# A change to a kernel

A Trainium2 kernel in raw Bass. Each change is traced through the code before it is run; then its result is given, and at the end why.

## The inputs

From the reference program:

~~~python
D_MODEL = 1024
BATCH = 1
SEQ = 256
DEPTH = 2
N_A = DEPTH // 2
N_B = DEPTH - N_A
CONV_W = 3
HEAD_DIM = 64
N_HEADS = D_MODEL // HEAD_DIM
N_KV_HEADS = 4
GROUP = N_HEADS // N_KV_HEADS
WINDOW = 128
BLOCK = 128
ROT_DIM = HEAD_DIM // 4
ROPE_THETA = 500000.0
D_FF = ((8 * D_MODEL // 3 + 255) // 256) * 256
EPS = 1e-6
NEG = -1e30
DEPTH_2 = 1
MLA_HEADS = 8
Q_LORA_RANK = 256
KV_LORA_RANK = 128
QK_NOPE_DIM = 64
QK_ROPE_DIM = 32
V_HEAD_DIM = 64
MLA_SCALE = (QK_NOPE_DIM + QK_ROPE_DIM) ** -0.5
Q_BLOCK = 128
RET_HEADS = 8
RET_HEAD_DIM = 64
RET_CHUNK = 128
D_MIX = MLA_HEADS * V_HEAD_DIM + RET_HEADS * RET_HEAD_DIM
D_FF_2 = 2816
ROPE_THETA_2 = 10000.0
IN_SIZES = (Q_LORA_RANK, KV_LORA_RANK, QK_ROPE_DIM,
            RET_HEADS * RET_HEAD_DIM, RET_HEADS * RET_HEAD_DIM,
            RET_HEADS * RET_HEAD_DIM, RET_HEADS * RET_HEAD_DIM)
D_IN = sum(IN_SIZES)
SPLIT_POINTS = tuple(int(s) for s in np.cumsum(IN_SIZES)[:-1])
_drawn_inputs = setup_inputs
def setup_inputs(seed=0):
    out = dict(first_inputs(seed))
    for name, value in second_inputs(seed + 1).items():
        if name != "x":
            out[name + "_2"] = value
    return out
def setup_inputs(seed=0):
    import zlib
    import numpy as np
    out = dict(_drawn_inputs(seed))
    spreads = {}
    factors = {'b_sinks': 4.022,
     'ffn1_norm_2': 8.0,
     'mix_norm_2': 7.213,
     'q_norm_2': 8.0,
     'kv_norm_2': 8.0,
     'ffn2_norm_2': 23.341}
    for name, (base, spread) in spreads.items():
        noise = np.random.default_rng([zlib.crc32(name.encode()), seed]).standard_normal(out[name].shape)
        drawn = base * np.exp(spread * noise) if base else spread * noise
        out[name] = __import__('jax').numpy.asarray(drawn.astype(out[name].dtype))
    for name, factor in factors.items():
        out[name] = (out[name] * factor).astype(out[name].dtype)
    return out
~~~

## The kernel

This version passes the check below. Parts that the changes do not touch are left out, as marked.

~~~python
import math
from contextlib import ExitStack
import numpy as np
import concourse.bass as bass
from concourse import mybir
F32 = mybir.dt.float32
F32R = mybir.dt.float32r
BF16 = mybir.dt.bfloat16
I32 = mybir.dt.int32
ALU = mybir.AluOpType
ACT = mybir.ActivationFunctionType
AX = mybir.AxisListType
P = 128
D = 1024
# ... lines 15 to 18 left out
HEADS, KV_HEADS, HD = 16, 4, 64
# ... lines 20 to 26 left out
CHUNK = 1024
RING = 12
# ... lines 29 to 42 left out
MIX = Phase(True, 0, -FIRST, 0)
# ... lines 44 to 54 left out
B_INDEX, C_INDEX, LAST = 2, 5, 7
# ... lines 56 to 75 left out
STAGES = ((0, 2), (2, 4), (4, 8))
# ... lines 77 to 82 left out
def columns(n, p):
    t, a, first, count, _ = heads_of(n)
    return slice(8 * a + 4 * p + first, 8 * a + 4 * p + first + count)
# ... lines 86 to 104 left out
    for half in range(2):
# ... lines 106 to 110 left out
def split(step, c):
    step("high", c)
    step("low", c)
def refill(step, freed, n=None):
    for _ in range(len(freed) if n is None else min(n, len(freed))):
# ... lines 116 to 144 left out
def walk_first_block(step):
# ... lines 146 to 151 left out
    split(step, 0)
    step("norm", 0)
    step("high", 1)
# ... lines 155 to 157 left out
    split(step, 2)
    step("T", 0, 0, 0)
    split(step, 3)
    step("Y", 0, 0, 0)
    step("high", 4)
    step("low_half", 4, 0)
def walk_second_block(step):
    step("G", 0, 1, 0)
    step("low_half", 4, 1)
    step("high", 5)
    step("low_half", 5, 0)
    step("low_half", 5, 1)
    split(step, 6)
    step("D", 0, 0, 0)
    step("T", 0, 1, 0)
    split(step, 7)
    step("norm", 1)
    step("Y", 0, 1, 0)
def walk_third_block(step):
# ... lines 177 to 181 left out
    step("high", 8)
    step("T", 1, 0, 0)
    step("Y", 0, 2, 0)
    step("high", 9)
    step("Y", 1, 0, 0)
    step("low", 8)
    step("G", 1, 1, 0)
    step("low", 9)
    step("D", 1, 0, 0)
    split(step, 10)
    split(step, 11)
# ... lines 193 to 215 left out
def walk_ffn_end(ph, step, freed):
# ... lines 217 to 224 left out
    if ph is not FFN1:
        step("spread", 0, following, 1)
    step("high", g + RING)
    step("G", 1, last, 0)
    if ph is FFN1:
        step("spread", 0, following, 1)
    else:
        step("low", g + RING)
        step("high", g + RING + 1)
# ... lines 234 to 237 left out
    step("low", g + RING if ph is FFN1 else g + RING + 1)
    step("rest", 0, following, 0)
    freed += [*range(g + (1 if ph is FFN1 else 2), g + ph.cg), *range(ph.d_chunk(last - 1), ph.d_chunk(last - 1) + ph.kd)]
# ... lines 241 to 247 left out
def walk_opening(ph, step, freed):
    behind = [freed.pop(0) + RING for _ in range(4)]
    for c in behind[:3]:
        step("high", c)
    if ph is FFN4:
        for c in behind[:3]:
            step("low", c)
    elif ph is FFN3:
        walk_join(step, 1, ph.index - 1)
    if ph is FFN2:
# ... lines 258 to 260 left out
    if ph is not FFN4:
        step("low", behind[0])
        step("low", behind[1])
    step("squares", 1, ph.index)
    step("T", 0, 0, 0)
    if ph is not FFN4:
        step("low", behind[2])
    step("high", behind[3])
    step("gain", 1, ph.index, 0)
    step("low", behind[3])
# ... lines 271 to 274 left out
    if ph is not FFN4:
        step("reload", ph.index - 1)
    walk_ffn_second(ph, 1, 0, step, freed)
def walk_ffn_step(ph, s, shift, step, freed, open_end=None):
# ... lines 279 to 310 left out
def walk_ffn(eng, ph, step, trips, freed, open_end=None):
    per = RING // (ph.cg + ph.kd)
# ... lines 313 to 322 left out
    if ph is FFN4:
# ... lines 324 to 331 left out
def walk_attention(step, freed):
# ... lines 333 to 345 left out
    step("high", behind_join[0])
    step("second", 0, 0)
    step("high", behind_join[1])
# ... lines 349 to 351 left out
    step("high", behind_join[2])
    step("join", 1, FFN1.index, 1)
    step("second_low", 0, 1)
    for c in behind_join:
        step("low", c)
# ... lines 357 to 463 left out
def walk_latent(step, freed):
# ... lines 465 to 516 left out
    step("high", behind_maxima)
    projects(3, 0, range(2, 4))
    step("MS", 0)
    step("low", behind_maxima)
# ... lines 521 to 628 left out
def build(nc, x_in, opening_in, stream, consts_in, table_in, pos_in, posts_in, out):
    with ExitStack() as ctx:
        def sem(name):
            return ctx.enter_context(nc.semaphore(name))
        def rows2(name):
            return [sem(f"{name}{t}") for t in range(2)]
        at = [(nc.sbuf_base + 63) // 64 * 64]
        def place(name, shape, dt, offset=None):
            size = int(np.prod(shape[1:])) * (2 if dt == BF16 else 4)
            if offset is None:
                offset = at[0]
                at[0] += (size + 63) // 64 * 64
            assert offset + size <= nc.sbuf_usable_end, (name, offset + size)
            return nc.alloc_sbuf_tensor_at(name, shape, dt, offset=offset)
        raw = place("raw", [P, RAW * CHUNK], F32)
        w_high_at = at[0]
        w_high = place("w_high", [P, RING * CHUNK], F32R)
        w_low = place("w_low", [P, RING * CHUNK], F32R)
        xTh = [place(f"xTh{t}", [P, KT, P], F32R) for t in range(2)]
        xt_at = at[0]
# ... lines 649 to 665 left out
        at[0] += (w_high_at - at[0]) % 512
        actT_at = at[0]
# ... lines 668 to 671 left out
        union = at[0]
# ... lines 673 to 682 left out
        at[0] = union
# ... lines 684 to 691 left out
        xF = [place(f"xF{t}", [P, D], F32, union + 38 * 1024 + 4 * D * t) for t in range(2)]
        end_aTh = place("end_aTh", [P, 2, P], F32R, union + 34 * 1024)
        end_aTl = place("end_aTl", [P, 2, P], F32R, union + 35 * 1024)
        rtmp = [place(f"rtmp{i}", [P, 12, ROT_HALF], F32, actT_at + 384 * i) for i in range(4)]
        at[0] = union
        mqT = place("mqT", [QK, MLA_HEADS, SEQ], F32)
        rqT = place("rqT", [P, 4, SEQ], F32, union)
        rkT = place("rkT", [P, 4, SEQ], F32, union + 4 * SEQ * 4)
        mkT_at = at[0]
        mkT = place("mkT", [QK, MLA_HEADS, SEQ], F32)
        lat_at = at[0]
        lat = [place(f"lat{t}", [P, LATENT], F32) for t in range(2)]
        at[0] = lat_at + 4 * P * 8
        mq_at = at[0]
        mq = place("mq", [P, MLA_HEADS, QK], F32)
        mk = place("mk", [P, MLA_HEADS, QK], F32)
        mv_at = at[0]
        mv = [place(f"mv{t}", [P, 512], F32) for t in range(2)]
        sq = [place(f"sq{i}", [P, 512], F32, mv_at + 2048 * i) for i in range(2)]
        roS = place("roS", [P, 4, SEQ], F32, lat_at)
# ... lines 712 to 714 left out
        p_at = at[0]
        mp = [place(f"mp{i}", [P, 2, SEQ], F32) for i in range(2)]
        latf = place("latf", [P, 3, P], F32, p_at)
        mpT_at = at[0]
        mpT = [place(f"mpT{i}", [P, 4 * P], F32) for i in range(2)]
        sd = [place(f"sd{i}", [P, 2, 2, SEQ], F32, p_at + i * 4096) for i in range(2)]
        yo = [place(f"yo{t}", [P, 512], F32, p_at + 2048 * t) for t in range(2)]
        ttmp = [place(f"ttmp{i}", [P, 8, RHALF], F32, (p_at + 2048, p_at + 3072, mpT_at + 2048, mpT_at + 3072)[i]) for i in range(4)]
        late_ttmp = [place(f"late_ttmp{i}", [P, 8, RHALF], F32, lat_at + 1024 * i) for i in range(4)]
        dm_at = [mq_at + 1536 * i for i in range(4)] + [mkT_at + 1536 * i for i in range(4)]
# ... lines 725 to 750 left out
        pD = [ctx.enter_context(nc.psum_tensor(f"pD{t}", [P, D], F32)) for t in range(2)]
# ... lines 752 to 755 left out
        w_high_done = sem("w_high_done")
        w_split = sem("w_split")
# ... lines 758 to 803 left out
        def slot(c):
            return c % RING * CHUNK
        def split_count(c, shift=0):
            return c + 1 + shift * RING
        def split_done(eng, c, shift=0):
            eng.wait_ge(w_split, split_count(c, shift))
        def raw_of(c):
            if RAW <= c < RAW + EARLY:
                return early[:, (c - RAW) * CHUNK:(c - RAW + 1) * CHUNK]
            return raw[:, c % RAW * CHUNK:(c % RAW + 1) * CHUNK]
        def x_number(p, second=0):
            return p + second + (1 if p > B_INDEX else 0)
        def x_made(eng, t, number, halves=(0, 1)):
            for half in halves:
                eng.wait_ge((xT_left, xT_right)[half][t], number + 1)
        def freed_by(ph, b, out_part):
            return ph.d_chunk(b) + ph.kd if out_part else ph.g_chunk(b) + ph.cg
        def beside(ph, t, b):
            return ph in (FFN2, FFN3, FFN4) and t == 0 and b == 1
        def turned_in_product(ph, t, b):
            return ph in ((FFN2, FFN3, FFN4) if t == 0 else (FFN1, FFN2, FFN3)) and turned_by_pe(ph, t, b)
        def turned_h(t, p, half):
            if t == 1 and p == FFN3.index:
                return pD[1][:, 512 * half:512 * half + 512]
            return (pG, pT)[half][t][:]
        def act_parts(ph, t, b):
            return (end_aTh, end_aTl) if t and turned_in_product(ph, t, b) else (aTh[t], aTl[t])
        def gate_bank(ph, t, b):
            if beside(ph, t, b):
                return pG[1][:]
            return pD[t][:, 512:D] if ph.mixer and b == 0 else pG[t][:]
        def turned_by_pe(ph, t, b):
            return b == (ph.nb - 1 if t else 0)
        def network(ph):
            return (FFN1, FFN2, FFN3, FFN4).index(ph)
        def turned_act(ph, t, b):
            if turned_by_pe(ph, t, b):
                return pT[t][:, 0:256].rearrange("p (k a r) -> p k a r", k=2, a=4)
            return aF[t][:].rearrange("p (a k r) -> p k a r", a=4, k=2)
        def moved_block(ph, t, b, shift):
            return network(ph) * (ph.nb - 1) + b + t + shift * (RING // (ph.cg + ph.kd))
        def stage_gained(i, t):
            end = STAGES[i][1]
            if end % 4 == 0:
                return hg_ready[t], end // 4
            return x_gained, 2 * sum(b % 4 > 0 for a, b in STAGES[:i]) + t + 1
        def x_count(i):
            return 3 + i + (1 if i < 3 else 2)
        def branch_done(eng, t, k, half):
            if half == 0:
                eng.wait_ge(d_half[t], k + 1)
            elif t == 0:
                eng.wait_ge(d_done0, k + 1)
            else:
                eng.wait_ge(w_freed, [FFN1.first_chunk, B_FIRST, FFN2.first_chunk, FFN3.first_chunk,
                                      C_FIRST, FFN4.first_chunk, N_CHUNKS][k])
        def turned_bank(n, p):
            return pT[p][:] if n == SETS - 1 else pD[(0, 1, 0, 1, 1)[n]][:, 512 * p:512 * p + 512]
        def pv_bank(t, a):
            return pG[t][:] if a else pD[t][:, 0:512]
        def unit(x, n, p, extra):
            count, keys = heads_of(n)[3:]
            wide = P * keys + 1
            return x[p][:, 0:count * wide].rearrange("p (x k) -> p x k", x=count)[:, :, 0:wide - 1 + extra]
        def proj_done(eng, j, t):
            if t == 0:
                eng.wait_ge(proj_done0, j + 1)
            else:
                eng.wait_ge(w_freed, B_FIRST + 4 * (j + 1))
        def x_product(eng, i, t):
            if t == 0:
                eng.wait_ge(proj_done0, x_count(i))
            else:
                eng.wait_ge(w_freed, C_X[i] + 4)
        def x_bank(i, t):
            return pG[0][:] if (i, t) == (1, 0) else pD[t][:, 0:512]
        block = ctx.enter_context(nc.Block())
        @block.sync
        def _(sp):
            def start(ph):
                def load_opening(i):
                    a, b = STAGES[i]
                    begin = P * a * (2 * P + MIX.cols)
                    middle = begin + P * (b - a) * 2 * P
                    end = P * b * (2 * P + MIX.cols)
                    sp.dma_start(xt[:, 2 * P * a:2 * P * b],
                                 opening_in[begin:middle].rearrange("(p n) -> p n", p=P)).then_inc(xt_loaded[i], 16)
                    sp.dma_start(first_w[:, MIX.cols * a:MIX.cols * b],
                                 opening_in[middle:end].rearrange("(p n) -> p n", p=P)).then_inc(first_loaded[i], 16)
                def load_raw(c):
                    sp.dma_start(raw[:, c * CHUNK:(c + 1) * CHUNK], stream[c]).then_inc(w_loaded[c], 16)
                def load_h(t):
                    sp.dma_start(h[t][:], x_in[P * t:P * (t + 1), :]).then_inc(h_loaded[t], 16)
                for i in range(len(STAGES)):
                    load_opening(i)
                load_raw(0)
                load_h(0)
                load_raw(1)
                sp.dma_start(consts[:, C_ID:C_FEATS], consts_in[:, C_ID:C_FEATS]).then_inc(ident_loaded, 16)
                load_raw(2)
                load_raw(3)
                for i in range(EARLY):
                    sp.dma_start(raw_of(RAW + i), stream[RAW + i]).then_inc(early_loaded[i], 16)
                load_h(1)
            def load_behind(c, shift):
                if c >= RAW and c < RAW + EARLY:
                    return
                n = c + (RAW + EARLY if c < RAW else RAW)
                if n >= N_CHUNKS:
                    return
                split_done(sp, c, shift)
                if c in HALVED and isinstance(shift, int) and shift == 0:
                    sp.wait_ge(half_low, HALVED.index(c) + 1)
                src = stream[n] if isinstance(shift, int) else stream[bass.ds(shift * RING + n, 1)].rearrange("o p n -> p (o n)")
                sp.dma_start(raw_of(n), src).then_inc(w_loaded[n % RAW], 16)
            def low(c, ph):
                load_behind(c, 0)
            def low_half(c, half, ph):
                if half:
                    load_behind(c, 0)
            def refill(first, n, shift, ph):
                for c in range(first + RING, first + RING + n):
                    if c < N_CHUNKS:
                        load_behind(c, shift)
            def V(t, b, shift, ph):
                sp.wait_ge(aB_ready[t], moved_block(ph, t, b, shift))
                for a in range(4):
                    sp.dma_start(aF[t][:, 64 * a:64 * a + 64], aB[t][32 * a:32 * a + 32, :]).then_inc(aF_moved[t], 16)
            def spread(t, p, half, ph):
                sp.wait_ge(hB_ready, MOVED.index((t, p, half)) + 1)
                first = 512 * half
                for a in range(2):
                    sp.dma_start(xF[t][:, first + 128 * a:first + 128 * a + 128],
                                 hg[t][32 * a:32 * a + 32, first:first + 512]).then_inc(hF_moved[half], 16)
            def finish(ph):
                sp.wait_ge(out_by_pool, 1)
                sp.dma_start(out[0:P, 0:512], hg[0][:, 0:512]).then_inc(out_stored, 16)
                sp.wait_ge(out_by_act, 1)
                sp.dma_start(out[0:P, 512:D], hg[0][:, 512:D]).then_inc(out_stored, 16)
                for quarter in (2, 3):
                    sp.wait_ge(out_by_dve, quarter - 1)
                    sp.dma_start(out[P:2 * P, 256 * quarter:256 * quarter + 256], hg[1][:, 256 * quarter:256 * quarter + 256]).then_inc(out_stored, 16)
                sp.wait_ge(out_stored, 80)
            steps = dict(start=start, low=low, low_half=low_half, R=refill, V=V, spread=spread, finish=finish)
            walk(sp, lambda name, *a, ph=None: steps[name](*a, ph) if name in steps else None)
        @block.gpsimd
        def _(pool):
# ... lines 951 to 1001 left out
            def low_right(t, high, low, number):
                pool.wait_ge(xh_ready[t], 2 * number + 2)
                pool.tensor_tensor(low[t][:, 4:8, :].rearrange("p k r -> p (k r)"), hg[t][:, 512:1024],
                                   high[t][:, 4:8, :].rearrange("p k r -> p (k r)").bitcast(F32),
# ... lines 1006 to 1045 left out
            def rope(t, part, ph):
# ... lines 1047 to 1050 left out
                qk = qkv[t][:, (1024 if part else 256):(1536 if part else 1024)].rearrange("p (a f) -> p a f", f=HD)
# ... lines 1052 to 1075 left out
            def VC(t, ph):
                pool.wait_ge(vm_ready, t + 1)
                pool.wait_ge(mn_ready, 4 * t + 3)
                z = rv[t][:].rearrange("p (a f) -> p a f", f=HD)
                pool.tensor_tensor(z, z, gn[t][:, 0, :].unsqueeze(2).broadcast_to([P, RET_HEADS, HD]), ALU.subtract).then_inc(vc_ready, 1)
# ... lines 1081 to 1087 left out
            def finish(ph):
# ... lines 1089 to 1091 left out
                for half in range(2):
                    pool.wait_ge(h_ready[0], 2 * FFN4.index + half + 1)
                    weighted(0, slice(512 * half, 512 * half + 512)).then_inc(end_weights, 1)
# ... lines 1095 to 1107 left out
        def _(sc):
            def split_high(c, static, shift):
# ... lines 1110 to 1116 left out
                sc.activation(w_high[:, slot(static):slot(static) + CHUNK], raw_of(static), ACT.Copy).then_inc(w_high_done, 1)
# ... lines 1118 to 1128 left out
            def high(c, ph):
                split_high(c, c, 0)
            def square(t, p, half):
# ... lines 1132 to 1135 left out
                cols = slice(512 * half, 512 * half + 512)
                sc.activation(junk[t][:, cols], h[t][:, cols], ACT.Square, scale=D ** -0.5,
                              accum_out=ss[t][:, half:half + 1]).then_inc(ss_ready[t], 1)
            def high_part(t, high, n, half):
                sc.wait_ge(hg_ready[t], n + half + 1)
                sc.activation(high[t][:, 4 * half:4 * half + 4, :].rearrange("p k r -> p (k r)"),
                              hg[t][:, 512 * half:512 * half + 512], ACT.Copy).then_inc(xh_ready[t], 1)
            def high_parts(t, high, n):
                for half in range(2):
                    high_part(t, high, n, half)
# ... lines 1146 to 1164 left out
            def finish(ph):
                left, right, third, fourth = slice(0, 512), slice(512, 1024), slice(512, 768), slice(768, 1024)
# ... lines 1167 to 1182 left out
            def weigh(t, k, half, ph):
                if k < POST_NORMS:
                    branch_done(sc, t, k, half)
                    cols = slice(512 * half, 512 * half + 512)
                    sc.activation(junk[t][:, cols], pD[t][:, cols], ACT.Square, scale=D ** -0.5,
# ... lines 1188 to 1204 left out
            def T(t, b, shift, ph):
# ... lines 1206 to 1226 left out
                if ph is FFN1 and t == 1 and b == 1:
# ... lines 1228 to 1233 left out
            def proj(j, t, c, ph):
                if c == 3:
# ... lines 1236 to 1238 left out
                    src = pG[t][:] if j == 2 else pD[t][:, 512 * j:512 * j + 512]
                    sc.activation(qkv[t][:, 512 * j:512 * j + 512], src, ACT.Copy, scale=rr[t]).then_inc(qkv_ready[t], 1)
            def QKT(t, part, ph):
                if part == 0:
                    sc.wait_ge(qkT_psum[t], 1)
                    sc.activation(kT[:, :, P * t:P * (t + 1)], pD[t][:, 0:256].rearrange("p (a r) -> p a r", a=2),
# ... lines 1245 to 1341 left out
            def gate_r(t, ph):
                x_product(sc, 4, t)
                sc.wait_ge(rT_psum, 2 * t + 2)
                sc.activation(rqk[t][:, 512:1024], pD[t][:, 0:512], ACT.Copy, scale=rr[t]).then_inc(rgate, 1)
# ... lines 1346 to 1349 left out
            def MAT(t, ph):
                x_product(sc, 4, t)
                sc.wait_ge(mpv_done, 4 * (t + 1))
                sc.activation(xTh[t][:, 0:4, :].rearrange("p k r -> p (k r)"), pD[t][:, 512:1024], ACT.Copy).then_inc(cath_ready[t], 1)
# ... lines 1354 to 1362 left out
            steps = dict(start=start, exp_table=exp_table, silu_table=silu_table, high=high, R=refill, turn=turn, parts=parts, squares=squares, gain=gain, norm=norm, second=second, finish=finish,
# ... lines 1364 to 1366 left out
        def _(ve):
# ... lines 1368 to 1373 left out
            def split_low(c, static):
                ve.wait_ge(w_high_done, c + 1)
                ve.tensor_tensor(w_low[:, slot(static):slot(static) + CHUNK], raw_of(static),
                                 w_high[:, slot(static):slot(static) + CHUNK].bitcast(F32), ALU.subtract).then_inc(w_split, 1)
# ... lines 1378 to 1386 left out
            def low(c, ph):
                split_low(c, c)
            def low_half(c, half, ph):
                ve.wait_ge(w_high_done, c + 1)
                cols = slice(slot(c) + 512 * half, slot(c) + 512 * half + 512)
                ve.tensor_tensor(w_low[:, cols], raw_of(c)[:, 512 * half:512 * half + 512],
                                  w_high[:, cols].bitcast(F32), ALU.subtract).then_inc(half_low if half else w_split, 1)
            def gained_stage(t, a, b):
                cols = slice(P * a, P * b)
# ... lines 1396 to 1403 left out
            def gained_spread(t, p, col, half):
                ve.wait_ge(hF_moved[half], 32 * moves_until(t, p, half))
                ve.wait_ge(hF_sent[half], 32 * moves_until(t, p, half))
                cols = slice(512 * half, 512 * half + 512)
# ... lines 1408 to 1416 left out
            def low_left(t, high, low, number):
                ve.wait_ge(xh_ready[t], 2 * number + 1)
                ve.tensor_tensor(low[t][:, 0:4, :].rearrange("p k r -> p (k r)"), hg[t][:, 0:512],
                                 high[t][:, 0:4, :].rearrange("p k r -> p (k r)").bitcast(F32),
# ... lines 1421 to 1433 left out
            def spread(t, p, half, ph):
                cols = slice(512 * half, 512 * half + 512)
# ... lines 1436 to 1457 left out
            def finish(ph):
                k = FFN4.index
                left, right, third, fourth = slice(0, 512), slice(512, 1024), slice(512, 768), slice(768, 1024)
# ... lines 1461 to 1463 left out
                for half, cols in enumerate((left, right)):
                    branch_done(ve, 0, k, half)
                    added(0, cols, pD[0][:, cols]).then_inc(h_ready[0], 1)
# ... lines 1467 to 1469 left out
                added(1, left, pD[1][:, left]).then_inc(h_ready[1], 1)
                ve.wait_ge(d_quarter, 1)
                added(1, right, pD[1][:, right]).then_inc(h_ready[1], 1)
# ... lines 1473 to 1486 left out
            def tail(t, k, ph):
                if k < POST_NORMS:
                    ve.wait_ge(post_loaded, 16 * (k + 1))
                    for half in range(2):
                        cols = slice(512 * half, 512 * half + 512)
                        ve.wait_ge(pss_ready[t], 2 * k + half + 1)
                        chain(ve.tensor_tensor(hg[t][:, cols], pD[t][:, cols], post[:, cols], ALU.mult))
            def join(t, k, half, ph):
                cols = slice(512 * half, 512 * half + 512)
# ... lines 1496 to 1501 left out
                branch, factor = (hg, prr[t]) if k < POST_NORMS else (pD, 1.0 if k == C_INDEX else 0.5)
# ... lines 1503 to 1519 left out
            def T(t, b, shift, ph):
# ... lines 1521 to 1532 left out
                else:
                    ve.wait_ge(ah_ready[t], n)
                    high, low = act_parts(ph, t, b)
                    ve.tensor_tensor(low[:].rearrange("p k (a r) -> p k a r", a=4), turned_act(ph, t, b),
                                     high[:].rearrange("p k (a r) -> p k a r", a=4).bitcast(F32), ALU.subtract).then_inc(aT_ready[t], 1)
# ... lines 1538 to 1540 left out
            def rope(t, part, ph):
# ... lines 1542 to 1544 left out
                qk = qkv[t][:, 256:1024].rearrange("p (a f) -> p a f", f=HD)
# ... lines 1546 to 1552 left out
            def QKT(t, part, ph):
                ve.wait_ge(qkT_psum[t], 2 + part)
                src = pG[t][:] if part else pD[t][:, 512:1024]
                ve.tensor_copy(qT[t][:, 4 * part:4 * part + 4, :].rearrange("p a r -> p (a r)"), src).then_inc(kqT_dve[t], 1)
            def S(n, ph):
                t, _, _, count, keys = heads_of(n)
                ve.wait_ge(s_done, n + 1)
                for p in range(2):
# ... lines 1561 to 1563 left out
                    for x in range(count):
                        chain(ve.tensor_tensor_reduce(unit(sm, n, p, 0)[:, x, :], pT[p][:, P * keys * x:P * keys * (x + 1)],
                                                      mask[:, P * (1 - t):SEQ], HD ** -0.5, NEG, ALU.add, ALU.max,
# ... lines 1567 to 1583 left out
            def LAT(t, ph):
                ve.wait_ge(latT_psum, t + 1)
                g = feats[:, GAIN_LAT:GAIN_LAT + 3].unsqueeze(2).broadcast_to([P, 3, P])
                ve.tensor_tensor(latf[:], pD[t][:, 512:896].rearrange("p (k r) -> p k r", k=3), g, ALU.mult).then_inc(latf_ready, 1)
                ve.wait_ge(lath_ready, t + 1)
                ve.tensor_tensor(latTl[:], latf[:], latTh[:].bitcast(F32), ALU.subtract).then_inc(latT_ready, 1)
            def RROPE(t, part, ph):
# ... lines 1591 to 1593 left out
                z = rqk[t][:, 512 * part:512 * part + 512].rearrange("p (a f) -> p a f", f=HD)
                co, si = (x[:, t, :].unsqueeze(1).broadcast_to([P, 8, RHALF]) for x in (cos2, sin2))
                x1, x2 = z[:, :, 0:RHALF], z[:, :, RHALF:HD]
# ... lines 1597 to 1602 left out
            def RSUM(ph):
                z = rqk[1][:, 512:1024].rearrange("p (a f) -> p a f", f=HD)
                sums(z[:, :, 0:RHALF], z[:, :, RHALF:HD], [x[:] for x in late_ttmp]).then_inc(rrope_done[1], 1)
# ... lines 1606 to 1656 left out
            def VC(t, ph):
                ve.wait_ge(x_out[t], 4)
                chain(ve.tensor_reduce(gn[t][:, 0, :], rv[t][:].rearrange("p (a f) -> p a f", f=HD), AX.X, ALU.add))
                joined()
                ve.tensor_scalar(gn[t][:, 0, :], gn[t][:, 0, :], 1.0 / HD, None, ALU.mult).then_inc(vm_ready, 1)
# ... lines 1662 to 1664 left out
            def RM(i, ph):
                ve.wait_ge(rs_psum, i + 1)
                if i == 0:
                    ve.wait_ge(mpT_psum, 8)
                if i == 1:
                    ve.wait_ge(mpv_done, 8)
                if i >= 2:
                    ve.wait_ge(rpv_done, i - 1)
                ve.wait_ge(dm_ready, 2 * i + 2)
                for jt in range(2):
                    for x in range(2):
                        ve.scalar_tensor_tensor(sd[i % 2][:, x, jt, :], pG[x][:, SEQ * jt:SEQ * (jt + 1)], HD ** -0.5,
                                                dm[2 * i + x][:, P * (1 - jt):P * (3 - jt)], ALU.mult, ALU.mult).then_inc(sd_ready, 1)
            def GNvar(part, ph):
                ve.wait_ge(var_psum, part + 1)
                ve.tensor_scalar(gn[part][:, 2, :], pT[0][:, 8 * part:8 * part + 8], EPS, None, ALU.add).then_inc(gn_var, 1)
            def GNout(part, ph):
                gated = rqk_both[:, :, 512 + 256 * part:768 + 256 * part].rearrange("p t (a f) -> p t a f", f=HD)
                r = gn[part][:, 3, :].rearrange("p (t a) -> p t a", t=2).unsqueeze(3).broadcast_to([P, 2, 4, HD])
                ve.wait_ge(silu_ready, 1)
                ve.wait_ge(gn_r, part + 1)
                ve.tensor_tensor(gated, gated, r, ALU.mult).then_inc(gs_ready, 1)
            def RY(t, ph):
                ve.wait_ge(catT_psum, t + 1)
                ve.wait_ge(ros_ready, 2)
                ve.tensor_tensor(yo[t][:].rearrange("p (i r) -> p i r", i=4), roS[:, :, P * t:P * (t + 1)],
                                 pG[t][:].rearrange("p (i r) -> p i r", i=4), ALU.mult).then_inc(yo_ready, 1)
            def MAT(t, ph):
                ve.wait_ge(cath_ready[t], 1)
                ve.tensor_tensor(xTl[t][:, 0:4, :].rearrange("p k r -> p (k r)"), pD[t][:, 512:1024],
                                 xTh[t][:, 0:4, :].rearrange("p k r -> p (k r)").bitcast(F32), ALU.subtract).then_inc(catT_ready[t], 1)
            def RL(t, ph):
                ve.wait_ge(cath_ready[t], 2)
                ve.tensor_tensor(xTl[t][:, 4:8, :].rearrange("p k r -> p (k r)"), yo[t][:],
                                 xTh[t][:, 4:8, :].rearrange("p k r -> p (k r)").bitcast(F32), ALU.subtract).then_inc(catT_ready[t], 1)
            steps = dict(start=start, low=low, R=refill, opening=opening, low_half=low_half, turn=turn, parts=parts, second=second, second_low=second_low, spread=spread, gain=gain, rest=rest, finish=finish, tail=tail, join=join, G=G, V=V, T=T, Y=Y,
                         rope=rope, QKT=QKT, S=S, N=N, AT=AT, LAT=LAT, KPE=KPE, U=U, RROPE=RROPE, RSUM=RSUM, MT=MT, MS=MS, MN=MN, VC=VC, RT=RT, RM=RM, GNvar=GNvar, GNout=GNout,
                         MAT=MAT, RY=RY, RL=RL)
            walk(ve, lambda name, *a, ph=None: steps[name](*a, ph) if name in steps else None)
        @block.tensor
        def _(pe):
            def three_passes(dst, ah, al, where, n, start, stop, low_ready=None, split=None, half=None):
                hi, lo = w_high[:, where:where + n], w_low[:, where:where + n]
                if split is not None:
                    pe.wait_ge(w_high_done, split)
                pe.matmul(dst, ah, hi, start=start, stop=False)
                if split is None and half is None:
                    pe.matmul(dst, ah, lo, start=False, stop=False)
                if low_ready:
                    pe.wait_ge(*low_ready)
                if split is None and half is None:
                    return pe.matmul(dst, al, hi, start=False, stop=stop)
                pe.matmul(dst, al, hi, start=False, stop=False)
                if split is not None:
                    pe.wait_ge(w_split, split)
                if half is not None:
                    pe.wait_ge(half_low, half)
                return pe.matmul(dst, ah, lo, start=False, stop=stop)
            def chunk_passes(pieces, low_ready=None, split=None):
                if split is not None:
                    pe.wait_ge(w_high_done, split)
                for dst, ah, al, where, n, start, stop in pieces:
                    pe.matmul(dst, ah, w_high[:, where:where + n], start=start, stop=False)
                if low_ready:
                    pe.wait_ge(*low_ready)
                for dst, ah, al, where, n, start, stop in pieces:
                    pe.matmul(dst, al, w_high[:, where:where + n], start=False, stop=False)
                if split is not None:
                    pe.wait_ge(w_split, split)
                for dst, ah, al, where, n, start, stop in pieces:
                    mm = pe.matmul(dst, ah, w_low[:, where:where + n], start=False, stop=stop)
                return mm
            def high_made(t, number, half):
                pe.wait_ge(xh_ready[t], 2 * number + half + 1)
                return (xT_left, xT_right)[half][t], number + 1
            def turned(dst, src):
                return pe.transpose(dst, src, ident)
            def start(ph):
                pe.wait_ge(warm_ready, 1)
                for _ in range(WARM_UPS):
                    pe.matmul(pD[1][:, 0:512], warm[:, 0:P], warm[:], start=True, stop=True)
            def first(ph):
                for i, (a, b) in enumerate(STAGES):
                    pe.wait_ge(first_loaded[i], 16)
                    for kt in range(a, b):
                        for t in range(2):
                            if kt == a:
                                pe.wait_ge(*stage_gained(i, t))
                            mm = pe.matmul(gate_bank(MIX, t, 0)[:, 0:MIX.cols], hg[t][:, kt * P:(kt + 1) * P],
                                           first_w[:, kt * MIX.cols:(kt + 1) * MIX.cols], start=kt == 0, stop=kt == KT - 1)
                            if kt == KT - 1:
                                mm.then_inc(first_done1 if t else g_done0, 1)
                pe.wait_ge(ident_loaded, 16)
            def turn(t, p, ph):
                if p == 0:
                    return
                for kt in range(KT):
                    if (t, p, kt // 4) in MOVED:
                        continue
                    if kt % 4 == 0:
                        pe.wait_ge(h_ready[t], 2 * (p - 1) + kt // 4 + 1)
                    mm = turned(turned_h(t, p, kt // 4)[:, kt % 4 * P:(kt % 4 + 1) * P], h[t][:, kt * P:(kt + 1) * P])
                    if kt % 4 == 3:
                        mm.then_inc(hT_psum[t], 1)
            def G(t, b, shift, ph):
                if ph.mixer and b == 0:
                    return
                c0 = ph.g_chunk(b)
                have = 0
                elsewhere = beside(ph, t, b)
                if b and not ph.mixer and not elsewhere:
                    pe.wait_ge(act_ready[t], ph.first_block + b + shift * (RING // (ph.cg + ph.kd)))
                if t == 1 and b == 0 and beside(ph, 0, 1):
                    pe.wait_ge(act_ready[0], ph.first_block + 2)
                if not ph.mixer:
                    for i in range(ph.cg):
                        low_ready = None
                        if b == 0 and i % 2 == 0:
                            low_ready = high_made(t, x_number(ph.index), i // 2)
                        if elsewhere and 2 * i == FIRST_TURN:
                            turn_act(0, 0, ph)
                        c = c0 + i
                        mm = chunk_passes([(gate_bank(ph, t, b)[:, 0:512], xTh[t][:, kt, :], xTl[t][:, kt, :], slot(c) + 512 * (kt % 2), 512,
                                               kt == 0, kt == KT - 1) for kt in (2 * i, 2 * i + 1)],
                                          low_ready, split_count(c, shift) if t == 0 else None)
                        if t == 1:
                            mm.then_inc(w_freed, 1)
                    if t == 0:
                        mm.then_inc(g_done0, 1)
                    return
                for kt in range(KT):
                    low_ready = None
                    if b == (1 if ph.mixer else 0) and kt % 4 == 0:
                        low_ready = high_made(t, x_number(ph.index), kt // 4)
                    if ph.mixer and b == 1 and kt == TURN_IN_PRODUCT[t]:
                        turn_gated(t, 0, ph)
                    half = split = None
                    if ph.mixer and t == 0:
                        half = next((i + 1 for i, c in enumerate(HALVED)
                                     if kt * ph.cols <= (c - c0) * CHUNK + 512 < (kt + 1) * ph.cols), None)
                    need = ((kt + 1) * ph.cols - 1) // CHUNK + 1
                    if need > have and t == 0:
                        split = split_count(c0 + need - 1, shift)
                    mm = three_passes(gate_bank(ph, t, b)[:, 0:ph.cols], xTh[t][:, kt, :], xTl[t][:, kt, :], slot(c0 + kt * ph.cols // CHUNK) + kt * ph.cols % CHUNK, ph.cols,
                                      kt == 0, kt == KT - 1, low_ready, split, half)
                    have = need
                    if t == 1 and (kt + 1) * ph.cols // CHUNK > kt * ph.cols // CHUNK:
                        mm.then_inc(w_freed, 1)
                    if t == 0 and kt == KT - 1:
                        mm.then_inc(g_done0, 1)
            def turn_act(t, b, ph):
                pe.wait_ge(act_ready[t], ph.first_block + b + 1)
                turned(pT[t][:, 0:P], act[t][:, 0:P])
                turned(pT[t][:, P:2 * P], act[t][:, P:2 * P]).then_inc(actT_psum[t], 1)
            def turn_gated(t, b, ph):
                pe.wait_ge(act_ready[t], ph.first_block + b + 1)
                turned(pT[t][:, 0:P], gate[t][:, 0:P])
                turned(pT[t][:, P:2 * P], act[t][:, 0:P]).then_inc(actT_psum[t], 1)
            def T(t, b, shift, ph):
                if ph.mixer:
                    if b:
                        turn_gated(t, b, ph)
                elif turned_by_pe(ph, t, b) and not turned_in_product(ph, t, b):
                    turn_act(t, b, ph)
            def Dn(t, b, shift, ph):
                n = ph.first_block + b + 1 + shift * (RING // (ph.cg + ph.kd))
                pe.wait_ge(ah_ready[t], n)
                low_ready = aT_ready[t], n
                last = b == ph.nb - 1
                high, low = act_parts(ph, t, b)
                if not last:
                    for k in range(ph.kd):
                        c = ph.d_chunk(b) + k
                        if b == ph.nb - 2 and k == 1 and turned_in_product(ph, 1, b + 1) and t == 1:
                            turn_act(1, b + 1, ph)
                        mm = chunk_passes([(pD[t][:, 512 * half:512 * half + 512], high[:, k, :], low[:, k, :], slot(c) + 512 * half, 512,
                                               b == 0 and k == 0, False) for half in range(2)],
                                          low_ready, split_count(c, shift) if t == 0 else None)
                        low_ready = None
                        if t == 1:
                            mm.then_inc(w_freed, 1)
                    return
                order = [(k, half) for half in range(2) for k in range(ph.kd)]
                ends = ph is FFN4 and t == 1
                for k, half in order[:2] if ends else order:
                    c = ph.d_chunk(b) + k
                    if t == 0 and half == 0:
                        split_done(pe, c, shift)
                    mm = three_passes(pD[t][:, 512 * half:512 * half + 512], high[:, k, :], low[:, k, :],
                                      slot(c) + 512 * half, 512, False, k == ph.kd - 1, low_ready)
                    low_ready = None
                    if t == 1 and half == 1:
                        mm.then_inc(w_freed, 1)
                    elif k == ph.kd - 1:
                        mm.then_inc(d_done0 if half else d_half[t], 1)
                for quarter in (2, 3) if ends else ():
                    dst = pT[0][:, 0:256] if quarter == 3 else pD[1][:, 512:768]
                    for k in range(ph.kd):
                        mm = three_passes(dst, high[:, k, :], low[:, k, :], slot(ph.d_chunk(b) + k) + 256 * quarter, 256,
                                          quarter == 3 and k == 0, k == ph.kd - 1)
                        if quarter == 3:
                            mm.then_inc(w_freed, 1)
                        elif k == ph.kd - 1:
                            mm.then_inc(d_quarter, 1)
            def proj(j, t, c, ph):
                dst = pG[t][:] if j == 2 else pD[t][:, 512 * j:512 * j + 512]
                high, low = (x2h, x2l) if j else (xTh, xTl)
                low_ready = None
                if j == 2 and c == 0:
                    x_made(pe, t, x_number(B_INDEX, 1))
                elif j < 2 and c % 2 == 0:
                    low_ready = high_made(t, x_number(B_INDEX, j), c // 2)
                w = B_FIRST + 4 * j + c
                mm = chunk_passes([(dst, high[t][:, kt, :], low[t][:, kt, :], slot(w) + 512 * (kt % 2), 512, kt == 0, kt == KT - 1)
                                      for kt in (2 * c, 2 * c + 1)], low_ready, split_count(w) if t == 0 else None)
                if t == 1:
                    mm.then_inc(w_freed, 1)
                elif c == 3:
                    mm.then_inc(proj_done0, 1)
            def QKT(t, part, ph):
                pe.wait_ge(rope_done, 2 * (2 * part + t + 1))
                if part == 0:
                    for i in range(2):
                        mm = turned(pD[t][:, P * i:P * (i + 1)], qkv[t][:, 256 + P * i:256 + P * (i + 1)])
                    mm.then_inc(qkT_psum[t], 1)
                for i in range(4):
                    first = 512 + 512 * part + P * i
                    mm = turned((pG[t][:] if part else pD[t][:, 512:1024])[:, i * P:(i + 1) * P], qkv[t][:, first:first + P])
                mm.then_inc(qkT_psum[t], 1)
            def S(n, ph):
                t, a, first, count, keys = heads_of(n)
                if n == 0:
                    x_made(pe, 1, x_number(B_INDEX, 1))
                if n in (0, 1):
                    pe.wait_ge(kqT_act, t + 1)
                    pe.wait_ge(kqT_dve[t], 1)
                if n in (3, 4):
                    pe.wait_ge(kqT_dve[t], 2)
                if n >= 1:
                    pe.wait_ge(sm_ready, 2 * n)
                for x in range(count):
                    for p in range(2):
                        part = slice(HD * p, HD * p + HD)
                        mm = pe.matmul(pT[p][:, P * keys * x:P * keys * (x + 1)], qT[t][part, 4 * a + first + x, :],
                                       kT[part, a, 0:P * keys], start=True, stop=True)
                mm.then_inc(s_done, 1)
            def PT(n, p, ph):
# ... lines 1912 to 1922 left out
            def PV(n, ph):
                t, a, first, count, keys = heads_of(n)
                turned_copied(n)
                for kt in range(keys):
                    for p in range(2):
                        kv = 2 * a + p
                        mm = pe.matmul(pv_bank(t, a)[HD * p:HD * p + HD, P * first:P * (first + count)],
                                       qkv[kt][:, HD * kv:HD * kv + HD], prT[p][:, P * count * kt:P * count * (kt + 1)],
                                       start=kt == 0, stop=kt == keys - 1)
                mm.then_inc(pv_done, 1)
            def out_product(t, kt, w):
                pieces = [(pD[t][:, 512 * half:512 * half + 512], xTh[t][:, kt, :], xTl[t][:, kt, :], slot(w) + 512 * half, 512,
                           kt == 0, kt == KT - 1) for half in range(2)]
                if kt < KT - 1:
                    mm = chunk_passes(pieces, None, split_count(w) if t == 0 else None)
# ... lines 1938 to 1952 left out
            def X(i, t, c, ph):
                n = LATENT if i == 0 else 512
                low_ready = None
                if i == 0 and c % 2 == 0:
                    low_ready = high_made(t, x_number(C_INDEX), c // 2)
# ... lines 1958 to 1960 left out
                mm = chunk_passes([(x_bank(i, t)[:, 0:n], xTh[t][:, kt, :], xTl[t][:, kt, :], slot(w) + 512 * (kt % 2), n, kt == 0, kt == KT - 1)
                                      for kt in (2 * c, 2 * c + 1)], low_ready, split_count(w) if t == 0 else None)
# ... lines 1963 to 1966 left out
            def LAT_(t, ph):
                pe.wait_ge(x_out[t], 1)
                for k in range(3):
                    mm = turned(pD[t][:, 512 + P * k:512 + P * (k + 1)], lat[t][:, P * k:P * (k + 1)])
                mm.then_inc(latT_psum, 1)
            def U(t, ph):
# ... lines 1973 to 1978 left out
                for k in range(3):
# ... lines 1980 to 1982 left out
                    for half in range(2):
                        if k < 2:
                            mm = three_passes((pG, pT)[half][0][:, 0:384], latTh[:, k, :], latTl[:, k, :], slot(w) + 384 * half, 384,
                                              k == 0, k == 1)
                        else:
                            mm = three_passes((pG, pT)[half][1][:], latTh[:, k, :], latTl[:, k, :], slot(w) + 512 * half, 512, True, True)
# ... lines 1989 to 2021 left out
            def MPV(v, ph):
                t, j = v // 4, v % 4
                pe.wait_ge(mpT_ready, v + 1)
                for kt in range(2):
                    for x in range(2):
                        hd = 2 * j + x
                        mm = pe.matmul(pD[t][HD * x:HD * (x + 1), 512 + P * j:512 + P * (j + 1)], mv[kt][:, HD * hd:HD * (hd + 1)],
# ... lines 2029 to 2041 left out
            def RS(i, ph):
# ... lines 2043 to 2047 left out
                for jt in range(2):
                    for x in range(2):
                        part = slice(HD * x, HD * (x + 1))
# ... lines 2051 to 2053 left out
            def RPV(i, ph):
# ... lines 2055 to 2057 left out
                for jt in range(2):
                    pe.wait_ge(sd_ready, 4 * i + 2 * jt + 2)
                    for x in range(2):
                        hd = 2 * i + x
                        mm = pe.matmul(pT[i // 2][HD * x:HD * (x + 1), SEQ * (i % 2):SEQ * (i % 2 + 1)], rv[jt][:, HD * hd:HD * (hd + 1)],
# ... lines 2063 to 2096 left out
    half, k, i, q = np.ix_(range(2), range(4), range(32), range(4))
    return (512 * half + 32 * (4 * q + k) + i).reshape(-1)
def weight_chunks(w):
# ... lines 2100 to 2107 left out
    def blocks(ph, inputs, output):
        found = {}
        wide = ph.cols // len(inputs)
        for b in range(ph.nb):
# ... lines 2112 to 2114 left out
            for k in range(ph.kd):
                q = np.arange(P)
                rows = P * b + q if ph.mixer else 2 * P * b + 64 * (q % 4) + 32 * k + q // 4
                found[ph.d_chunk(b) + k] = output[rows]
# ... lines 2119 to 2122 left out
        both = w["ffn_w_gate_up"][layer]
# ... lines 2124 to 2129 left out
    q = w["b_w_q"][0].reshape(D, HEADS, HD)[:, order, :].reshape(D, D)
    for j in range(2):
        parts.extend(sliced(q[:, 512 * j:512 * j + 512]))
    parts.extend(w["b_w_o"][0].reshape(HEADS, HD, D)[order].reshape(KT, P, D))
# ... lines 2134 to 2137 left out
    uq, ukv = w["w_uq_2"][0], w["w_ukv_2"][0].reshape(KV_RANK, MLA_HEADS, 2, HD)
# ... lines 2139 to 2151 left out
def shape_constants(feats):
# ... lines 2153 to 2161 left out
    c[:, C_MASK:C_MASK + P] = np.where(j > i, 0.0, NEG)
    c[:, C_MASK + P:C_MASK + 2 * P] = np.where(j <= i, 0.0, NEG)
# ... lines 2164 to 2167 left out
    for x in range(2):
        c[HD * x:HD * (x + 1), C_HALF + x] = 1.0 / HD
# ... lines 2170 to 2184 left out
    row = np.concatenate([w["b_sinks"][0], w["ret_decay_fwd_2"][0], w["ret_decay_bwd_2"][0]])
# ... lines 2186 to 2202 left out
~~~

## The check

Each version is built for the chip and then run in the instruction-level simulator with its race detector on. The run must end, and the outputs must be finite and agree with the reference within bounds. A version can fail by a data race, a semaphore race, a deadlock, NaN or inf, wrong values, a read of memory that it has not written, or a refusal by the build. The simulator fills memory that was never written with NaN and refuses most reads of bytes that still belong to an earlier tile.

## Change 1, to the kernel above

~~~diff
--- before.py
+++ after.py
@@ -1734,6 +1734,23 @@
                 for dst, ah, al, where, n, start, stop in pieces:
                     mm = pe.matmul(dst, ah, w_low[:, where:where + n], start=False, stop=stop)
                 return mm
+            def crossed(t, a, w, where, start):
+                for flip in range(2):
+                    for rows in range(2):
+                        half, part = rows ^ flip, slice(HD * rows, HD * rows + HD)
+                        mm = pe.matmul(pD[t][:, 512 * half:512 * half + 512], a[part, :],
+                                       w[part, where + 512 * half:where + 512 * half + 512], start=start and flip == 0, stop=False)
+                return mm
+            def crossed_passes(t, ah, al, where, start, low_ready=None, split=None):
+                if split is not None:
+                    pe.wait_ge(w_high_done, split)
+                crossed(t, ah, w_high, where, start)
+                if low_ready:
+                    pe.wait_ge(*low_ready)
+                crossed(t, al, w_high, where, False)
+                if split is not None:
+                    pe.wait_ge(w_split, split)
+                return crossed(t, ah, w_low, where, False)
             def high_made(t, number, half):
                 pe.wait_ge(xh_ready[t], 2 * number + half + 1)
                 return (xT_left, xT_right)[half][t], number + 1
@@ -1837,9 +1854,8 @@
                         c = ph.d_chunk(b) + k
                         if b == ph.nb - 2 and k == 1 and turned_in_product(ph, 1, b + 1) and t == 1:
                             turn_act(1, b + 1, ph)
-                        mm = chunk_passes([(pD[t][:, 512 * half:512 * half + 512], high[:, k, :], low[:, k, :], slot(c) + 512 * half, 512,
-                                               b == 0 and k == 0, False) for half in range(2)],
-                                          low_ready, split_count(c, shift) if t == 0 else None)
+                        mm = crossed_passes(t, high[:, k, :], low[:, k, :], slot(c), b == 0 and k == 0,
+                                            low_ready, split_count(c, shift) if t == 0 else None)
                         low_ready = None
                         if t == 1:
                             mm.then_inc(w_freed, 1)
~~~

### Trace

1. The diff, hunk by hunk.
 - Hunk 1 adds `crossed`: four matmuls on partitions 0-63 or 64-127 of `a` and `w`, into both 512-column banks of `pD[t]`.
 - Hunk 1 also adds `crossed_passes`: three `crossed` calls (high×high, low×high, high×low), with waits on `w_high_done`, `low_ready` and `w_split`.
 - Hunk 2, in `Dn`, replaces `chunk_passes` with `crossed_passes` in the `if not last` branch. The `w_freed` increment stays on the returned `mm`. No allocation or semaphore is added.

2. Are all products formed? In `crossed`, `half = rows ^ flip` gives this order:
 - mm1: flip 0, rows 0 (partitions 0-63), half 0.
 - mm2: flip 0, rows 1 (partitions 64-127), half 1.
 - mm3: flip 1, rows 0, half 1.
 - mm4: flip 1, rows 1, half 0.

 Half 0 gets mm1 + mm4 and half 1 gets mm2 + mm3. Each bank therefore receives all 128 contraction rows. The weight columns are `where + 512 * half`, with `where = slot(c)`: for c = 0 these are 0-511 and 512-1023, and for a chunk in slot 11 they are 11264-11775 and 11776-12287. Both lie inside `RING * CHUNK` = 12288. Summed over three passes, this matches the old `chunk_passes`.

3. Do the start flags clear a partial sum? The first call for b = 0, k = 0 has `start=True`, so mm1 starts half 0 and mm2 starts half 1. Each half is 512 fp32 = 2048 B, one bank, and the stationary operand has 128 columns, so all four quadrants are cleared and written. mm3 and mm4 have `start and flip == 0` false and add. Passes two and three pass `False`; so do k = 1 and middle blocks. The last block's `three_passes(... False, k == ph.kd - 1 ...)` adds onto both. The accumulation algebra closes.

4. Are the semaphore waits kept? For t = 0, `w_high_done` is awaited at `split_count(c, shift)` before the first `w_high` read, and `w_split` at the same count before `crossed(t, ah, w_low, ...)`. With c = 4 and shift 0 both values are 5. `low_ready = aT_ready[t], n` is awaited before any read of `al`. The `pe.wait_ge(ah_ready[t], n)` at the top of `Dn` covers `ah`. For t = 1, split is None as before. The order of waits equals that in `chunk_passes`, so no new deadlock edge arises.

5. Does `w_freed` now fire early? It sits on mm4 of the third call. The Trainium skill's TensorE page states that matmuls, row-tiled ones included, finish in program order. mm4 finishing therefore means mm1 to mm3 have finished, so the slot is free when `w_freed` rises. Its count per chunk is still one.

6. Are the operands legal? `high[:, k, :]` becomes `a[part, :]`, 64 partitions by 128 columns, and `w[part, ...]` starts on the same partition, 0 or 64. Both start at row-tile positions. `S` uses the same geometry with `qT[t][part, ...]`, HD = 64 and 128 stationary columns. `w_high` and `w_low` are F32R, as in the old matmuls. The output is still [128, 512] fp32, one bank. No refusal follows from these lines.

7. Which PSUM banks do neighbouring row tiles write? Splitting K makes rows 0-63 and rows 64-127 two separate row tiles that can run in the array together. The pair mm1/mm2 goes to half 0 and half 1, different banks, which is safe. What about mm2 and mm3? mm2 is row tile 64-127 into half 1; mm3 is row tile 0-63, also into half 1. mm3 shares no row group with mm2. Its row group is occupied only by mm1, which was issued before mm2 and streams the same 512 columns.

8. Can anything hold mm3 until mm2 has finished writing? Between them in `crossed` there is no wait, only the loop step of `flip`. mm1 starts first and mm2 a few ns later, so mm1 leaves rows 0-63 while mm2 is still finishing. mm3 can then write half 1 beside mm2. In-order completion does not keep their writes apart in time. The Trainium skill's PSUM page says different row tiles may not access one bank at the same time, that software must synchronise them, and that two such writes into one bank × quadrant raise a collision, or give silently wrong sums at small widths. Here the width is 512 columns and all four quadrants coincide.

9. Does the same occur between calls? mm4 of the first pass is rows 64-127 into half 0; the next pass's mm1 is rows 0-63 into half 0. A wait on `low_ready` stands between passes one and two, and one on `w_split` between passes two and three for t = 0. Those order against ScalarE/VectorE work, not against mm4, and are often already met. For t = 1, k = 1, nothing stands there at all. So each chunk contains three mm2/mm3 meetings and also mm4/mm1 meetings.

10. Does the code already mix row tiles in one bank elsewhere? `S` writes `pT[p]` with `part` chosen by the same p, so each row tile keeps to its own bank; `RM` reads head x of the scores from `pG[x]`. `PV` and `MPV` put p or x on output partitions 64 apart with a full-K operand, which is column tiling. None of the printed uses sends two row tiles to one bank, so the change brings a new kind of access.

11. The transition to the last block: its `three_passes` uses all 128 rows, including the row group of the preceding mm4, so it queues behind it and is no row-tile pair. `turn_act(1, b + 1, ph)` writes `pT`, another bank. Both close.

12. Weighing: values, flags, waits and bounds all hold. The remaining fault is mm2 against mm3 in half 1 of `pD[t]`, recurring on every non-last chunk with no ordering between the row tiles. The expectation is a report of a PSUM bank conflict between two TensorE writes at the first such `Dn`. The uncertainty is whether the race detector treats queue order on TensorE as enough. If it does, the sums are right and the version passes.

Verdict before the run: it fails with a data race (chance of passing: 33 in 100).

### Result

The version failed with a data race.

~~~text
PsumBankConflict: PSUM bank conflict (core 0): PE WRITE(pD0) and the earlier PE WRITE(pD0) both use PSUM bank 1, partitions 0-31, and nothing orders them: the earlier instruction is PE instruction #52 and engine PE is only synchronized with PE instructions through #32. PSUM collision: two Tensor Engine matmuls from different row tiles (stationary operands at SBUF partitions 64 and 0, tiling mode 64x128) write the same PSUM bank quadrant (partitions 0-127 and 0-127) without ordering. The PE array runs different row tiles of one tiling mode concurrently; on trn2 this is NRT error 1004 (PSUM_COLLISION) at 4 or more fp32 columns per matmul and silently wrong sums at 1-2 columns.
Prior Instruction I-5042 :  PE Matmult out=[dt.float32@pD0_set+512:[[1024, 128], [1, 512]]] in=[dt.float32r@w_high_50_set+790016:[[12288, 64], [1, 512]], dt.float32r@aTh0_79_set+16384:[[256, 64], [1, 128]]] start_tensor_calc=True stop_tensor_calc=False tile_size=(64, 128) tile_position=(64, 0) 
Current Instruction I-5043 :  PE Matmult out=[dt.float32@pD0_set+512:[[1024, 128], [1, 512]]] in=[dt.float32r@w_high_50_set+3584:[[12288, 64], [1, 512]], dt.float32r@aTh0_79_set:[[256, 64], [1, 128]]] start_tensor_calc=False stop_tensor_calc=False tile_size=(64, 128) tile_position=(0, 0) 
~~~

## Trying a fix

Steps 7 to 9 found it. I-5042 is mm2, rows 64-127 into `pD0` bank 1; I-5043 is mm3, rows 0-63 into that bank. PE is synchronized only through #32, before #52. A repair needs completion of one bank pairing awaited before the swap, in each block.

~~~diff
--- before.py
+++ after.py
@@ -756,4 +756,5 @@
         w_high_done = sem("w_high_done")
         w_split = sem("w_split")
+        rows_done0 = sem("rows_done0")
         w_freed = sem("w_freed")
         first_loaded = [sem(f"first_loaded{i}") for i in range(len(STAGES))]
@@ -1735,21 +1736,20 @@
                     mm = pe.matmul(dst, ah, w_low[:, where:where + n], start=False, stop=stop)
                 return mm
-            def crossed(t, a, w, where, start):
-                for flip in range(2):
-                    for rows in range(2):
-                        half, part = rows ^ flip, slice(HD * rows, HD * rows + HD)
-                        mm = pe.matmul(pD[t][:, 512 * half:512 * half + 512], a[part, :],
-                                       w[part, where + 512 * half:where + 512 * half + 512], start=start and flip == 0, stop=False)
+            def crossed(t, a, w, where, flip, start):
+                for rows in range(2):
+                    half, part = rows ^ flip, slice(HD * rows, HD * rows + HD)
+                    mm = pe.matmul(pD[t][:, 512 * half:512 * half + 512], a[part, :],
+                                   w[part, where + 512 * half:where + 512 * half + 512], start=start, stop=False)
                 return mm
-            def crossed_passes(t, ah, al, where, start, low_ready=None, split=None):
+            def crossed_passes(t, ah, al, where, flip, start, low_ready=None, split=None):
                 if split is not None:
                     pe.wait_ge(w_high_done, split)
-                crossed(t, ah, w_high, where, start)
+                crossed(t, ah, w_high, where, flip, start)
                 if low_ready:
                     pe.wait_ge(*low_ready)
-                crossed(t, al, w_high, where, False)
+                crossed(t, al, w_high, where, flip, False)
                 if split is not None:
                     pe.wait_ge(w_split, split)
-                return crossed(t, ah, w_low, where, False)
+                return crossed(t, ah, w_low, where, flip, False)
             def high_made(t, number, half):
                 pe.wait_ge(xh_ready[t], 2 * number + half + 1)
@@ -1851,13 +1851,20 @@
                 high, low = act_parts(ph, t, b)
                 if not last:
-                    for k in range(ph.kd):
-                        c = ph.d_chunk(b) + k
-                        if b == ph.nb - 2 and k == 1 and turned_in_product(ph, 1, b + 1) and t == 1:
-                            turn_act(1, b + 1, ph)
-                        mm = crossed_passes(t, high[:, k, :], low[:, k, :], slot(c), b == 0 and k == 0,
-                                            low_ready, split_count(c, shift) if t == 0 else None)
-                        low_ready = None
-                        if t == 1:
-                            mm.then_inc(w_freed, 1)
+                    ended = 0 if ph.mixer else network(ph) + 1
+                    rows_done = first_done1 if t else rows_done0
+                    for flip in range(2):
+                        if flip:
+                            pe.wait_ge(rows_done, ph.first_block + b + 1 - ended + t + shift * (RING // (ph.cg + ph.kd)))
+                        for k in range(ph.kd):
+                            c = ph.d_chunk(b) + k
+                            if flip and b == ph.nb - 2 and k == 1 and turned_in_product(ph, 1, b + 1) and t == 1:
+                                turn_act(1, b + 1, ph)
+                            mm = crossed_passes(t, high[:, k, :], low[:, k, :], slot(c), flip, b == 0 and k == 0 and flip == 0,
+                                                low_ready, split_count(c, shift) if t == 0 and flip == 0 else None)
+                            low_ready = None
+                            if flip and t == 1:
+                                mm.then_inc(w_freed, 1)
+                        if not flip:
+                            mm.then_inc(rows_done, 1)
                     return
                 order = [(k, half) for half in range(2) for k in range(ph.kd)]
~~~

Each row tile keeps one bank until the awaited increment proves the first pairing complete; then both swap. The next block's `ah_ready` wait likely orders the return swap, because `aTh` is reused. For t = 1 the count continues `first_done1`, whose printed increment is one earlier PE matmul, hence the added `t`; waiters for 1 stay safe if no left-out line adds to it. The block count and the return to full-row matmuls are the remaining risks. Chance of passing: 76 in 100.

The patched version passed the check.

The pass confirms that awaiting the first pairing before the swap closes the reported conflict, and it bears out both counts; the patched version was not run on a chip. It cures the fault and keeps the half-row matmuls, giving up overlap between the pairings and raising `w_freed` for k = 0 later. The return swap through `ah_ready`, and `first_done1` having no other increment, were guesses at left-out lines. No hunk was tested alone.

## Why change 1 failed

The deciding rule is in the message and in the Trainium skill's PSUM page: different row tiles of one tiling mode run concurrently and may not write one bank × quadrant unordered. Queue order does not serve. Before the change, `chunk_passes` gave each matmul `high[:, k, :]` or `low[:, k, :]`, all 128 partitions, so no two row tiles met in `Dn`.

A chip would meet this fault too: the skill page reports error 1004 from 4 fp32 columns up, and these matmuls write 512. This kernel on a chip: not run.

The trace in hindsight. The forecast was right, and step 8 decided it. Two steps are false in a detail.

Step 7 says mm1 "streams the same 512 columns". mm1 reads columns `where` to `where + 511`; mm2 and mm3 read `where + 512` to `where + 1023`. In the reported call that is 3072-3583 against 3584-4095. Step 3 says that the last block "adds onto both" halves; for `FFN4` with t = 1 the last quarter goes to `pT[0][:, 0:256]` with a fresh start, so columns 768-1023 of `pD[1]` get no addition there. The change leaves that code as it was, and the finding depends on neither detail. The `low_ready` wait that step 9 names stands only for k = 0, for t = 0 as well, because `low_ready` is `None` after the first chunk of a block.

Step 12's doubt, whether queue order on TensorE is enough for the detector, is settled: it is not. The mm4/mm1 meetings of step 9 were not reached in the failing run, since the check stopped at the earlier pair. The patched version has none inside a block, because all passes and chunks of one pairing precede the swap; between blocks it relies on the wait on `ah_ready`. It keeps step 11's return to full-row matmuls, and the check accepted that. The left-out score writes behind `RM` in step 10 were inferred.

To carry over. When a change splits a matmul's contraction rows into row tiles, list bank, quadrants and row tile for every pair of matmuls that no completion wait orders, adjacent or not, across call boundaries too. Two different row tiles of one tiling mode writing one PSUM bank and quadrant need an ordering stronger than TensorE queue order.
